# A change to a kernel

A Trainium2 kernel in raw Bass. Each change is traced through the code before it is run; then its result is given, and at the end why.

## The inputs

From the reference program:

~~~python
D_MODEL = 1024
BATCH = 1
SEQ = 512
DEPTH = 2
GRID_W = 64
CTX_LEN = 256
MLA_HEADS = 8
MLA_NOPE = 64
MLA_ROPE = 32
MLA_V = 64
MLA_QK = MLA_NOPE + MLA_ROPE
MLA_WIDTH = MLA_HEADS * MLA_V
Q_RANK = 256
KV_RANK = 128
SC_WIDTH = 256
SC_K = 3
CF_WIDTH = 256
CF_K = 31
D_MIX = MLA_WIDTH + SC_WIDTH + CF_WIDTH
IN_SPLITS = (Q_RANK, KV_RANK, MLA_ROPE, MLA_WIDTH, SC_WIDTH, SC_WIDTH, SC_WIDTH, SC_WIDTH, 2 * CF_WIDTH, CF_WIDTH)
D_IN = Q_RANK + KV_RANK + MLA_ROPE + MLA_WIDTH + 4 * SC_WIDTH + 3 * CF_WIDTH
ROPE_THETA = 10000.0
Q_BLOCK = 128
EPS = 1e-6
LN_EPS = 1e-5
DEPTH_2 = 1
HEAD_DIM = 64
N_HEADS_DIL = 8
N_HEADS_FOX = 8
D_DIL = N_HEADS_DIL * HEAD_DIM
D_FOX = N_HEADS_FOX * HEAD_DIM
D_MIX_2 = D_DIL + D_FOX
D_IN_2 = 3 * D_DIL + 3 * D_FOX + N_HEADS_FOX
DILATED_BRANCHES = ((128, 1), (512, 4), (2048, 16))
SEG = 128
BLOCK_Q = 128
N_BUCKETS = 32
MAX_DISTANCE = 2048
N_GROUPS = 4
EXPERTS_PER_GROUP = 8
N_EXPERTS = N_GROUPS * EXPERTS_PER_GROUP
D_EXPERT = 256
def setup_inputs(seed=0):
    out = dict(first_inputs(seed))
    for name, value in second_inputs(seed + 1).items():
        if name != "x":
            out[name + "_2"] = value
    return out
def setup_inputs(seed=0):
    import zlib
    import numpy as np
    out = dict(_drawn_inputs(seed))
    spreads = {}
    factors = {'q_norm_w': 8.0,
     'kv_norm_w': 5.466,
     'q_head_norm_w': 8.0,
     'k_head_norm_w': 8.0,
     'cf_conv_b': 3.1,
     'cf_ln_w': 4.962,
     'cf_ln_b': 4.354,
     'cf_pw_b': 3.43,
     'out_norm_dil_2': 4.054,
     'out_norm_fox_2': 3.52,
     'ffn_norm_2': 3.076,
     'b_router_group_2': 8.0,
     'b_router_expert_2': 8.0,
     'final_norm_2': 2.739}
    for name, (base, spread) in spreads.items():
        noise = np.random.default_rng([zlib.crc32(name.encode()), seed]).standard_normal(out[name].shape)
        drawn = base * np.exp(spread * noise) if base else spread * noise
        out[name] = __import__('jax').numpy.asarray(drawn.astype(out[name].dtype))
    for name, factor in factors.items():
        out[name] = (out[name] * factor).astype(out[name].dtype)
    return out
~~~

## The kernel

This version passes the check below. Parts that the changes do not touch are left out, as marked.

~~~python
from contextlib import ExitStack
import numpy as np
import concourse.bass as bass
from concourse import mybir
F32 = mybir.dt.float32
F32R = mybir.dt.float32r
I32 = mybir.dt.int32
U32 = mybir.dt.uint32
ACT = mybir.ActivationFunctionType
ALU = mybir.AluOpType
AX = mybir.AxisListType
NX = 512
NC = 256
NT = NX + NC
D = 1024
# ... lines 16 to 29 left out
SMALL = {}
def _small_columns():
    at = 0
# ... lines 33 to 39 left out
class Queue:
    def __init__(self, sem):
        self.sem, self.count, self.ops = sem, 0, []
    def __call__(self, make, *after, signal=True):
        self.ops.append((_tokens(after), make, (self.sem, 1) if signal else None))
# ... lines 45 to 48 left out
    def dma(self, out, src, slot, *after):
        slot.count += 16
        self.ops.append((_tokens(after), lambda e: e.dma_start(out, src), (slot.sem, 16)))
        return (slot.sem, slot.count)
# ... lines 53 to 57 left out
    def run(self, e, ops, seen):
        for op in ops:
            if op[0] == "register":
                _, name, ap, after, top = op
# ... lines 62 to 64 left out
            if op[0] == "guard":
                _, test, body, raised = op
# ... lines 67 to 73 left out
            after, make, signal = op
# ... lines 75 to 79 left out
            if signal:
                ins.then_inc(*signal)
# ... lines 82 to 87 left out
class Buf:
    def __init__(self, ap, slot=None):
        self.ap, self.free, self.slot, self.was = ap, [], slot, None
class Ring:
    def __init__(self, bufs):
        self.bufs = list(bufs)
    def take(self):
        b = self.bufs.pop(0)
        assert b.free is not None, "taken before its last readers are known"
        b.was, b.free = b.free, None
        self.bufs.append(b)
        return b
    def hold(self):
        b = self.take()
        self.bufs.remove(b)
        return b
    def release(self, b):
        self.bufs.append(b)
# ... lines 106 to 115 left out
def plan(items, base, end):
    rng = np.random.default_rng(0)
    order = sorted(items, key=lambda x: (-(x[3] - x[2]), -x[1]))
    weight = {x[0]: float(i) for i, x in enumerate(order)}
    for _ in range(20000):
        placed = []
        for name, size, a, b in sorted(items, key=lambda x: weight[x[0]]):
            size = (size + 31) // 32 * 32
            spans = sorted((o, o + s) for _, o, s, p, q in placed if not (q < a or b < p))
            at = base
            for lo, hi in spans:
                if at + size <= lo:
                    break
                at = max(at, hi)
# ... lines 130 to 138 left out
def setup(nc, ctx, dram):
    K = Ctx()
    K.nc, K.d = nc, dram
    sem = lambda name: ctx.enter_context(nc.semaphore(name))
    K.pe, K.act, K.dve, K.pool, K.sp = (Queue(sem(n)) for n in ("s_pe", "s_act", "s_dve", "s_pool", "s_sp"))
    K.slot = lambda name: Slot(sem(name))
    kb = 1024
    row = NT * 4
# ... lines 147 to 157 left out
    for l, a in ((0, 0), (1, 50)):
# ... lines 159 to 161 left out
        items += [
            (f"hxh{l}", 16 * kb, a if l == 0 else 42, a + 24), (f"hxl{l}", 16 * kb, a if l == 0 else 42, a + 24),
            (f"hch{l}", 8 * kb, a if l == 0 else 44, a + (24 if l == 0 else 10)), (f"hcl{l}", 8 * kb, a if l == 0 else 44, a + (24 if l == 0 else 10)),
            (f"cqw{l}", 3 * row, a + 10, a + 20), (f"krT{l}", row, a + 10, a + 10), (f"krN{l}", 6 * 32 * 4, a + 10, a + 20),
            (f"wkr{l}", 1024, a + 10, a + 10), (f"wkrh{l}", 1024, a + 10, a + 10), (f"wkrl{l}", 1024, a + 10, a + 10),
            (f"wuq{l}", 6 * kb, a + 10, a + 20), (f"wukv{l}", 4 * kb, a + 10, a + 20), (f"pw{l}", 2 * kb, a + 10, a + 24),
# ... lines 168 to 171 left out
            (f"qT{l}", 4 * r, a + 30, a + 30), (f"kT{l}", 4 * row, a + 30, a + 30),
            (f"P{l}", 4 * row, a + 30, a + 30), (f"PTa{l}", 12 * kb, a + 30, a + 30), (f"PTb{l}", 6 * kb, a + 30, a + 30),
            (f"PTc{l}", 4 * kb if l == 0 else 32, a + 30, a + 30), (f"og{l}", 3 * kb, a + 30, a + 30),
            (f"wo{l}", 48 * kb, a + 40, a + 42),
            (f"yax{l}", 16 * kb, a + 30, a + 40 + 2 * l), (f"ysx{l}", 8 * kb, a + 20, a + 40 + 2 * l), (f"ypx{l}", 8 * kb, a + 24, a + 40 + 2 * l),
        ]
        if l == 0:
            items += [("yac0", 8 * kb, 30, 42), ("ysc0", 4 * kb, 20, 42), ("ypc0", 4 * kb, 24, 42)]
    items += [
        ("small2", 4 * SMALL2["n"], 0, 199), ("xN", 16 * kb, 100, 199), ("hh2", 16 * kb, 92, 113), ("hl2", 16 * kb, 92, 113),
        ("wf", 256, 92, 110), ("wfh", 256, 92, 110), ("wfl", 256, 92, 110),
        ("tmpf", 4 * 2 * kb, 110, 130), ("fC", 2 * kb, 110, 120), ("self", 4 * kb, 110, 110), ("sel", 4 * kb, 110, 120),
        ("vdil", 8 * kb, 100, 113), ("vfox", 8 * kb, 100, 120), ("q2", 8 * kb, 110, 120), ("k2", 8 * kb, 110, 120),
        ("tab", 3 * 2 * kb, 110, 113), ("lnn", 2 * kb, 110, 113), ("tri", 2 * kb, 110, 120),
        ("P2", 6 * 2 * kb, 110, 120), ("PT2", 16 * kb, 110, 120),
# ... lines 187 to 194 stand in the diff
    base = 16512
    K.at = plan(items, base, 229344)
    def sb(name, shape, dt=F32, where=None, skip=0):
        return nc.alloc_sbuf_tensor_at(name, shape, dt, offset=K.at[where or name] + skip)
    K.sb = sb
    return K
class Weights:
    def __init__(self, K, srcs):
        self.K, self.srcs, self.done = K, srcs, []
        self.raw = [Buf(K.sb(f"raw{i}", [128, 1024], F32, "raw", 4096 * i), K.slot(f"s_raw{i}")) for i in range(2)]
        self.hi = [Buf(K.sb(f"whi{i}", [128, 1024], F32R, "whi", 4096 * i)) for i in range(2)]
        self.lo = [Buf(K.sb(f"wlo{i}", [128, 1024], F32R, "wlo", 4096 * i)) for i in range(2)]
        self.loaded, self.limit, self.place = [], len(srcs), {}
        self.load()
        self.load()
    def load(self):
        i = len(self.loaded)
        if i < len(self.srcs):
            b = self.raw[i % 2]
            self.loaded.append(self.K.sp.dma(b.ap[:, :], self.srcs[i], b.slot, b.free))
    def split(self):
        K, i = self.K, len(self.done)
# ... lines 217 to 220 left out
        t_hi = K.act(lambda e: e.activation(hi.ap[:, :], raw.ap[:, :], ACT.Copy), self.loaded[i], hi.free)
        t_lo = K.pool(lambda e: e.tensor_tensor(lo.ap[:, :], raw.ap[:, :], hi.ap[:, :].bitcast(F32), ALU.subtract),
                      self.loaded[i], t_hi, lo.free)
        raw.free = [t_hi, t_lo]
        hi.free = lo.free = None
# ... lines 226 to 231 left out
    def release(self, i, tok):
        hi, lo, _, _ = self.done[i]
        hi.free = lo.free = [tok]
# ... lines 235 to 237 left out
    def add(self, steps, rate, wait=0):
# ... lines 239 to 252 left out
        self.hi, self.lo, self.t_hi, self.t_lo = hi, lo, t_hi, t_lo
def mm3(K, dst, ws, xs, gap=None, order=None):
    tok = None
    order = order or list(range(len(ws)))
# ... lines 257 to 269 left out
    hi, lo, t_hi, t_lo = w
# ... lines 271 to 274 left out
    sb = K.sb
    K.ident = sb("ident", [128, 128])
    K.ones = sb("ones", [128, 128])
    K.ctab = sb("ctab", [128, 4, 32])
    K.stab = sb("stab", [128, 4, 32])
    K.small = sb("small", [128, SMALL["n"]])
    K.c2T = sb("c2T", [128, KT, 32])
    K.nhalf = sb("nhalf", [128, 16])
    K.mod = sb("mod", [128, 2, 4, KT, 2])
    K.rope_w = sb("rope_w", [128, 4, 32])
    K.rope_t = sb("rope_t", [128, 4, 4, 32])
    K.stat = sb("stat", [128, 256])
    K.modrow = sb("modrow", [128, 512])
    K.t_small = sp.dma(K.small[:, :], d["small"], K.slot("s_small"))
    K.t_ident = act.dma(K.ident[:, :], d["ident"], K.slot("s_ident"))
    K.t_ones = dve(lambda e: e.memset(K.ones[:, :], 1.0))
    K.t_nhalf = dve(lambda e: e.memset(K.nhalf[:, :], -0.5))
    t = dve(lambda e: e.memset(K.c2T[:, :, :], 0.0))
    K.t_c2 = act(lambda e: e.activation(K.c2T[:, :, 0:2],
                                        K.small[:, SMALL["c"]:SMALL["c"] + 16].rearrange("p (k v) -> p k v", v=2),
                                        ACT.Silu), K.t_small, t)
    K.psum = K.ctx.enter_context(nc.psum_tensor("ps", [128, 4096], F32))
    ps = [Buf(K.psum[:, 1024 * i:1024 * i + 1024]) for i in range(4)]
    K.ps, K.px = Ring(ps[:2]), Ring(ps[2:])
    K.s_rope = K.slot("s_rope")
    K.t_mod_read = []
    K.beside = Beside()
def fence(K):
    return [q.last() for q in (K.pe, K.act, K.dve, K.pool)]
def small(K, name, l, n, i=0, cols=1):
    at = SMALL[name] + n * l + i
    return K.small[:, at:at + cols]
def mod_columns(K, l, part, view, pairs, tok, *after):
    dve, mod = K.dve, K.mod
    for c, js in enumerate(pairs):
        b = small(K, "b_mod", l, 24, 8 * part + 4 * c, 4).unsqueeze(2).to_broadcast([128, 4, 2])
        dst = mod[:, l, part, 4 * c:4 * c + 4, :]
# ... lines 312 to 319 left out
def mod_first(K, wm, t_wm):
# ... lines 321 to 329 left out
        tok = pe(lambda e, q=q: e.transpose(s.ap[:, 512 + 128 * q:640 + 128 * q], K.modrow[:, 128 * q:128 * q + 128], K.ident[:, :]),
                 t, K.t_ident, signal=q == 3)
    K.t_mod_read = [tok]
    view = s.ap[:, 512:1024].rearrange("p (t j r) -> p t j r", t=4, j=4)
    _, t_scale = mod_columns(K, 0, 1, view, ((2,), (3,)), tok)
    t_read, t = mod_columns(K, 0, 0, view, ((0,), (1,)), tok)
    s.free = [t_read]
    K.t_mod = [[t_scale, t], None]
def mod_loads(K):
# ... lines 339 to 341 left out
    def load(j):
        if j < len(jobs):
            l, part, q = jobs[j]
            g = wg[j % 6]
            g.tok = K.sp.dma(g.ap[:, :, :], d["w_mod"][l, 2 * q:2 * q + 2, :, 1024 * part:1024 * part + 1024].rearrange("k p c -> p k c"), g.slot, g.free)
    load(0)
    load(1)
    K.mod_jobs = wg, jobs, load
def mod_rest(K, after):
    pe, act = K.pe, K.act
    wg, jobs, load = K.mod_jobs
# ... lines 353 to 357 left out
        for at, (l, part, q) in enumerate(jobs):
# ... lines 359 to 384 left out
        K.t_mod[1] = [t_done[1, 0], t_done[1, 1]]
        K.t_gate = [t_done[0, 2], t_done[1, 2]]
    return steps()
class Norm:
    def __init__(self, K, nt, d=D, eps=EPS, nk=KT, ring=None, c=0):
        self.K, self.nt, self.d, self.eps, self.nk, self.k, self.c = K, nt, d, eps, nk, 0, c
        self.ring = ring or K.px
        self.s = self.ring.hold()
    def add(self, sq, tok):
        K, k = self.K, self.k
# ... lines 395 to 401 left out
        K, n = self.K, self.nt
        t = K.dve(lambda e: e.tensor_scalar(ms, self.s.ap[:, 0:n], 1.0 / self.d, self.eps, ALU.mult, ALU.add), self.tok, *after)
        self.s.free = [t]
        self.ring.release(self.s)
        return K.pool(lambda e: e.tensor_tensor(rstd, ms, K.nhalf[:, 0:n], ALU.pow), t, K.t_nhalf)
def across(K, rstd, t_rstd, nt, diag, t_diag_free, c=0):
# ... lines 408 to 411 left out
        tok = K.pe(lambda e, g=g, i=i: e.matmul(s.ap[:, 128 * i:128 * i + 128], K.ones[:, :], g.ap, start=True, stop=True),
                   t, s.was if i == 0 else None)
        g.free = [tok]
# ... lines 415 to 418 left out
    db.free = [t]
# ... lines 420 to 459 left out
def tmp_ring(K, name, n, width=816):
    return Ring([Buf(K.sb(f"{name}_{i}", [128, width], F32, name, 4 * width * i)) for i in range(n)])
def first_layer_block(K, l, hT, wt, w0, tmps):
    pe, act, dve, pool, sp, d, px = K.pe, K.act, K.dve, K.pool, K.sp, K.d, K.px
    both = l == 0
# ... lines 465 to 468 left out
    sb = lambda name, shape, dt=F32: K.sb(name + str(l), shape, dt)
# ... lines 470 to 473 left out
    after = fence(K)
# ... lines 475 to 481 left out
        K.t_tab = [sp.dma(K.ctab[:, :, :], d["ctab"], K.slot("s_ctab")), sp.dma(K.stab[:, :, :], d["stab"], K.slot("s_stab"))]
# ... lines 483 to 491 left out
    def product(i, m=128, cols=None, pairs=None):
        s = K.ps.take()
        dst = [(s.ap[0:m, c:c + n], c // NX, 0, n) for c, n in (cols or segs)]
        ws = pairs or tile_pairs(wt.get(i), m)
        ws2 = [Pair(p.hi, p.lo, [p.t_hi, s.was], p.t_lo) for p in ws[:1]] + ws[1:]
        tok = mm3(K, dst, ws2, hT, beside.gap)
# ... lines 498 to 500 left out
    def ev_c(s, tok, name, i):
# ... lines 502 to 506 left out
        t2 = act(lambda e: e.activation(b.ap[:, 0:nn], s.ap[:, 0:nn], ACT.Square), tok, b.was)
        s.free = [t2]
# ... lines 509 to 538 left out
        s.free = b.free = [t]
# ... lines 540 to 564 left out
        buf.free = [t_hi, t_lo]
# ... lines 566 to 599 left out
    t_g = [None] * 6
    def ev_g(s, tok, name, i):
        dst = ga[:, i, :] if name == "ga" else gc[:, i, :]
        j = i if name == "ga" else 4 + i
        t_g[j] = act(lambda e: e.activation(dst, s.ap[:, 0:n_own], ACT.Silu), tok, after24)
        s.free = [t_g[j]]
# ... lines 606 to 625 left out
    def qkv():
# ... lines 627 to 637 left out
        for i in range(6):
# ... lines 639 to 673 left out
            t_r = pool(lambda e, ss=ss, rs=rs, lo=lo: e.tensor_tensor(rs[:, lo:16], ss[:, lo:16], K.nhalf[:, lo:16], ALU.pow), t, K.t_nhalf, K.st_free[i % 2])
# ... lines 675 to 698 left out
        K.free_rope = [pool.last()]
# ... lines 700 to 716 left out
        s.free = [t]
        (b0, ta), (b1, tb) = sq
        t2 = pool(lambda e: e.tensor_tensor(b1.ap[:, 0:nn], b1.ap[:, 0:nn], b0.ap[:, 0:nn], ALU.add), ta, tb)
        b0.free = [t2]
# ... lines 721 to 724 left out
        b1.free = [nz.add(b1.ap, t2)]
# ... lines 726 to 736 left out
        rb.free = [t]
# ... lines 738 to 754 left out
    for at, (name, i) in enumerate(TILES):
        if at == TILES.index(("sc_in", 0)):
            beside.drain() if both else None
# ... lines 758 to 769 left out
        s, tok = product(w0 + at, cols=all_segs if name == "ckv" else segs)
# ... lines 771 to 800 left out
    K.free_stat = fence(K)
    attention(K, l, st.qN, st.kN, st.vN, t_q, t_k, t_v, ga, t_g, yp)
    return yp
def attention(K, l, qN, kN, vN, t_q, t_k, t_v, ga, t_g, yp):
    pe, act, dve, pool = K.pe, K.act, K.dve, K.pool
    both = l == 0
    n_own = NT if both else NX
    sm = float(np.float32(QK) ** np.float32(-0.5))
    after = [pe.last(), act.last(), dve.last(), pool.last()]
    ring = lambda name, n, shape: Ring([Buf(K.sb(f"{name}{l}_{i}", [128, *shape], F32, f"{name}{l}", 4 * int(np.prod(shape)) * i)) for i in range(n)])
# ... lines 811 to 819 left out
    G = Ring([Buf(ps[:, 512 * i:512 * i + 512]) for i in range(4, 8)])
    for b in S2 + G.bufs:
        b.free = after
# ... lines 823 to 826 left out
    per = 5 if both else 4
# ... lines 828 to 833 left out
    def turn(h):
        b = h % 2
        need = heads[h - 2][2] if h >= 2 else after
        heads[h] = [[None, None], [None, None], None]
        pieces = [(1, 0), (1, 4), (0, 0)] + ([(0, 4)] if both else [])
        for which, t0 in pieces:
            src, toks, dst = ((qN, t_q, qT), (kN, t_k, kT))[which]
            w = (qs if which == 0 else small(K, "kh_w", l, 1))[0:QK, :]
            nt = 4 if t0 == 0 else 2
            s = G.take()
            for j in range(nt):
                tok = pe(lambda e, j=j, s=s, src=src, t0=t0: e.transpose(s.ap[0:QK, 128 * j:128 * j + 128], src[:, t0 + j, h, :], K.ident[:, :]),
                         toks[t0 + j], s.was if j == 0 else None, signal=j == nt - 1)
            c, n = 128 * t0, 128 * nt
            hi, lo = dst[0:QK, b, 0, c:c + n], dst[0:QK, b, 1, c:c + n]
            t_hi = act(lambda e, s=s, hi=hi, w=w, n=n: e.activation(hi, s.ap[0:QK, 0:n], ACT.Copy, scale=w), tok, need, t_qs)
            def rest(s=s, hi=hi, lo=lo, w=w, n=n, t_hi=t_hi, which=which, t0=t0):
                t_lo = dve(lambda e: e.scalar_tensor_tensor(lo, s.ap[0:QK, 0:n], w, hi.bitcast(F32), ALU.mult, ALU.subtract), t_hi, need)
                s.free = [t_lo]
                heads[h][which][t0 // 4] = (t_hi, t_lo)
            rests.append(rest)
            yield
    def scores(u):
# ... lines 857 to 874 left out
        P_ = P.take()
# ... lines 876 to 881 left out
        s.free = [t1]
# ... lines 883 to 892 left out
        P_, t, _, _, _ = Pn.pop(u)
# ... lines 894 to 899 left out
        done = []
        for n, (cols, dst) in enumerate(jobs):
# ... lines 902 to 912 left out
        P_.free = [tok]
# ... lines 914 to 931 left out
        s.free = [t]
        yh, yl = ya[i // 4]
        hi, lo = (y[:, p, c % NX:c % NX + n] for y in (yh, yl))
        t_hi = act(lambda e: e.activation(hi, b.ap[:, 0:n], ACT.Copy), t, after)
        t_lo = pool(lambda e: e.tensor_tensor(lo, b.ap[:, 0:n], hi.bitcast(F32), ALU.subtract), t, t_hi, after)
        b.free = [t_hi, t_lo]
        yp[i // 4][p] = Pair(yh[:, p, :], yl[:, p, :], t_hi, t_lo)
    for _ in turn(0):
# ... lines 940 to 968 left out
        b.free = fence(K)
def out_pass(K, l, seg, c, n, wt, w0, yp, src, dst, acc, tmps, after, last, side=None):
# ... lines 971 to 976 left out
        tok = mm3(K, [(s.ap[:, 0:n], seg, c, n)], ws, yp, None, [4, 5, 6, 7, 0, 1, 2, 3])
# ... lines 978 to 981 left out
        x, t_x, done = src(f)
# ... lines 983 to 985 left out
        s.free = [t]
# ... lines 987 to 1001 left out
    K.wt.limit = w0 + KT
def first_block(K):
    pe, act, dve, pool, sp, d, sb = K.pe, K.act, K.dve, K.pool, K.sp, K.d, K.sb
    begin(K)
    K.s_wkr, K.s_wuq, K.s_wukv, K.s_pw = (K.slot("s_" + n) for n in ("wkr", "wuq", "wukv", "pw"))
# ... lines 1007 to 1019 left out
    K.w_out = w_out
    M = K.moe = Ctx()
    M.h2d = K.nc.dram_tensor("h2d", [NX, D], F32).ap()
    M.ybuf = K.nc.dram_tensor("ybuf", [2 * NX, D], F32).ap()
# ... lines 1024 to 1083 left out
        def load(f):
            if f < KT:
                b = xr.take()
                ahead.append((b, act.dma(b.ap[:, 0:n], d["xc"][:, f, c:c + n], b.slot, b.was)))
# ... lines 1088 to 1112 left out
NE, DE = 32, 256
PAIRS, GROUPS = 16, 32
# ... lines 1115 to 1119 left out
def second_block(K, x1, t_x1, yp, out):
# ... lines 1121 to 1197 left out
    bk = K.bk
# ... lines 1199 to 1203 left out
    tri, lnn = sb("tri", [128, 512]), sb("lnn", [128, 512])
# ... lines 1205 to 1213 left out
    PT = sb("PT2", [128, 2, T2, 512])
# ... lines 1215 to 1231 left out
    def tile_product(p, which, at):
# ... lines 1233 to 1235 left out
        for c in range(4):
            for k in (2 * c, 2 * c + 1):
                for a, b, need, q in ((w[k].hi, hT[k].hi, (w[k].t_hi, hT[k].t_hi), 0), (w[k].hi, hT[k].lo, (hT[k].t_lo,), 1), (w[k].lo, hT[k].hi, (w[k].t_lo,), 2)):
                    tok = pe(lambda e, a=a, b=b, k=k, q=q: e.matmul(s.ap[:, :], a, b, start=k == 0 and q == 0, stop=k == KT - 1 and q == 2),
                             need, signal=k == KT - 1 and q == 2)
# ... lines 1241 to 1248 left out
        def rest():
# ... lines 1250 to 1262 left out
    def products():
        at = w0 + 8
# ... lines 1265 to 1271 left out
    def forget():
        fa, fb, fc = tmps.hold(), tmps.hold(), tmps.hold()
        A, B_, C_ = fa.ap[0:8, :], fb.ap[0:8, :], fc.ap[0:8, :]
# ... lines 1275 to 1280 left out
        t2 = dve(lambda e: e.tensor_scalar(C_, A, -1.0, 0.0, ALU.mult, ALU.max), fc.was)
# ... lines 1282 to 1291 left out
        t_c = act(lambda e: e.activation(fC[0:8, :], C_, ACT.Copy), t, t0)
        yield
        t1 = dve(lambda e: e.tensor_tensor(B_, C_, fC[0:8, :].bitcast(F32), ALU.subtract), t_c)
        yield
        t2 = act(lambda e: e.activation(fC[32:40, :], B_, ACT.Copy), t1, t0)
# ... lines 1297 to 1308 left out
    def scores(u):
        p, e_, i = units[u]
# ... lines 1311 to 1323 left out
        P_ = P.take()
# ... lines 1325 to 1337 left out
    def normalise(u):
        P_, t, c0, n, _ = Pn[u]
# ... lines 1340 to 1343 left out
    def turn_p(u):
        p, e_, i = units[u]
        P_, _, _, n, t = Pn[u]
# ... lines 1347 to 1350 left out
        dst = PT[:, e_, 0:i + 1, 128 * i:128 * i + 128]
        src = s.ap[:, 0:n].rearrange("p (t q) -> p t q", q=128)
        if u % 2:
            t1 = act(lambda e: e.activation(dst, src, ACT.Copy), tok, pv.t)
        else:
            t1 = dve(lambda e: e.tensor_copy(dst, src), tok, pv.t)
        s.free = [t1]
        t_pt.append(t1)
    def weigh(p):
# ... lines 1360 to 1374 left out
        def rest():
# ... lines 1376 to 1401 left out
    def split_out():
        done = fence(K)
# ... lines 1404 to 1438 left out
    for u in range(nu):
        p, e_, i = units[u]
# ... lines 1441 to 1464 left out
        if u >= 53:
            next(splits, None)
        if u >= 56:
            next(outs, None)
    weigh(HEADS - 1)()
    finish_turns()
    for _ in splits:
        pass
    for _ in outs:
        pass
    last_part(K, xN, t_x, lambda t_, c: out_product(1, t_, c), small2, t_small2)
    experts(K, xN, t_x, out)
def last_part(K, xN, t_x, product, small2, t_small2):
    pe, act, dve, pool, sp, d, sb, stat, bk = K.pe, K.act, K.dve, K.pool, K.sp, K.d, K.sb, K.stat, K.bk
    M = K.moe
    after = fence(K)
    row1, wr, rc = sb("row1", [128, D]), sb("wr", [128, KT, 36]), sb("rc", [128, RC["all"]])
    t_rows = sp.dma(row1[:, :], d["rows"][:, 0, :], K.slot("s_row1"), after)
    t_wr = sp.dma(wr[:, :, :], d["w_r"], K.slot("s_wr"), after)
    M.rc, M.t_rc = rc, sp.dma(rc[:, :], d["rc"], K.slot("s_rc"), after)
    E = M.experts = Experts(K)
    for b in E.bufs[:3]:
        b.free = after
# ... lines 1488 to 1494 stand in the diff
    t_rs, turned, M.t_h2d, t_L = [None] * T2, {}, [], [None] * T2
    def turn(t_):
        x = xT.take()
        done = []
        for c in range(2):
            s = bk.take()
            for k in range(4):
                tok = pe(lambda e, s=s, c=c, k=k: e.transpose(s.ap[:, 128 * k:128 * k + 128], xN[:, t_, 512 * c + 128 * k:512 * c + 128 * k + 128], K.ident[:, :]),
                         t_h[t_][c], s.was, signal=k == 3)
            dst, src = x.ap[:, 4 * c:4 * c + 4, :], s.ap[:, :].rearrange("p (k q) -> p k q", q=128)
            if c:
                done.append(dve(lambda e, dst=dst, src=src: e.tensor_copy(dst, src), tok, x.was))
            else:
                done.append(act(lambda e, dst=dst, src=src: e.activation(dst, src, ACT.Copy), tok, x.was))
            s.free = [done[-1]]
        turned[t_] = (x, done)
    def squares(t_):
        b = h2.take()
        t = act(lambda e: e.activation(b.ap[:, :], xN[:, t_, :], ACT.Square, accum_out=ms[:, t_:t_ + 1]), t_x[t_], b.was)
        t = dve(lambda e: e.tensor_scalar(ms[:, t_:t_ + 1], ms[:, t_:t_ + 1], 1.0 / D, EPS, ALU.mult, ALU.add), t)
        t_rs[t_] = pool(lambda e: e.tensor_tensor(rs[:, t_:t_ + 1], ms[:, t_:t_ + 1], K.nhalf[:, 0:1], ALU.pow), t)
        return b
    def logits(t_):
        x, t_xT = turned[t_]
        s = bk.take()
        for k in range(KT):
            tok = pe(lambda e, k=k: e.matmul(s.ap[:, 0:36], x.ap[:, k, :], wr[:, k, :], start=k == 0, stop=k == KT - 1), t_xT, t_wrs, s.was, signal=k == KT - 1)
        x.free = [tok]
        t_L[t_] = dve(lambda e: e.scalar_tensor_tensor(R.L[:, t_, :], s.ap[:, 0:36], rs[:, t_:t_ + 1], rc[:, RC["bias"]:RC["bias"] + 36], ALU.mult, ALU.add),
                      tok, t_rs[t_], M.t_rc)
        s.free = [t_L[t_]]
    def rows(t_, b):
        t = act(lambda e: e.activation(b.ap[:, :], xN[:, t_, :], ACT.Copy, scale=rs[:, t_:t_ + 1]), t_rs[t_])
        t = pool(lambda e: e.tensor_tensor(b.ap[:, :], b.ap[:, :], row1[:, :], ALU.mult), t, t_rows)
        M.t_h2d.append(sp.dma(M.h2d[128 * t_:128 * t_ + 128, :], b.ap[:, :], K.slot(f"s_h2{t_}"), t))
        b.free = [M.t_h2d[-1]]
    t_h = [[None, None] for _ in range(T2)]
    def both(t_, c):
        product(t_, c)
        t_h[t_][c] = t_x[t_]
    both(0, 0)
    t_wrs = dve(lambda e: e.tensor_tensor(wr[:, :, :], wr[:, :, :], small2[:, 17:25].unsqueeze(2).to_broadcast([128, KT, 36]), ALU.mult), t_wr, t_small2)
    both(0, 1)
    first = None
    for t_ in range(T2):
        b = squares(t_)
        if t_ + 1 < T2:
            both(t_ + 1, 0)
        if t_ == 2:
            R.some(first, 12)
        turn(t_)
        if t_ + 1 < T2:
            both(t_ + 1, 1)
        else:
            done = fence(K)
            for e_ in E.bufs[3:]:
                e_.free = done
            E.load(1)
        if t_ == 2:
            R.some(first, 99)
        logits(t_)
        rows(t_, b)
        if t_ == 1:
            first = R.choose(0, 2, t_L[0:2])
    E.load(1)
    inputs_of_experts(K, done)
    R.some(R.choose(2, 4, t_L[2:4]), 99)
    R.place()
class Experts:
    def __init__(self, K):
        self.K, self.n = K, 0
        self.bufs = []
        for i in range(5):
            b = Buf(None)
            b.gu = K.sb(f"we_gu{i}", [128, KT, 2 * DE], F32, f"we{i}")
            b.dn = K.sb(f"we_dn{i}", [128, 2, D], F32, f"we{i}", 16384)
            b.slots = [K.slot(f"s_gu{i}"), K.slot(f"s_dn{i}")]
            b.free = None
            self.bufs.append(b)
        self.ready = []
    def load(self, n=1):
        for _ in range(n):
            if self.n >= NE:
                return
            b = self.bufs[self.n % 5]
            free, b.free = b.free, None
            self.ready.append((b, self.K.sp.dma(b.gu[:, :, :], self.K.d["w_gu"][self.n], b.slots[0], free),
                               self.K.sp.dma(b.dn[:, :, :], self.K.d["w_dn"][self.n], b.slots[1], free)))
            self.n += 1
# ... lines 1584 to 1590 stand in the diff
        self.E4, self.key4, self.ng = new(T2, 4), new(T2, 4), new(T2, 4)
        self.M1, self.M2, self.A, self.w12 = new(T2, NE), new(T2, NE), new(T2, NE), new(T2, 2)
    def new(self, *shape, dt=None):
# ... lines 1594 to 1600 stand in the diff
            v = v.rearrange("p (a b) -> p a b", b=shape[1])
        if len(shape) == 3:
            v = v.rearrange("p (a b c) -> p a b c", b=shape[1], c=shape[2])
        return v
    def const(self, name, n):
        return self.K.moe.rc[:, RC[name]:RC[name] + n]
    def some(self, steps, n):
        for _ in range(n):
            if next(steps, self) is self:
                return
    def choose(self, a, b, t_L):
# ... lines 1612 to 1614 left out
        over = lambda v, m: v.unsqueeze(2).to_broadcast([128, v.shape[1], m])
        along = lambda v, m: v.unsqueeze(1).to_broadcast([128, m, v.shape[1]])
        m4, s4, g1, k1, v1, v2, ed, r = (cut(v) for v in (self.m4, self.s4, self.g1, self.k1, self.v1, self.v2, self.ed, self.r))
        E4, key4, ng, M1, M2, w12, A = (v[:, a:b, :] for v in (self.E4, self.key4, self.ng, self.M1, self.M2, self.w12, self.A))
        Lg, Le = self.L[:, a:b, 0:4], self.L[:, a:b, 4:36]
        t = [t_L, self.after]
        tt = lambda out, x, y, op: dve(lambda e: e.tensor_tensor(out, x, y, op), t)
        red = lambda out, x, op: dve(lambda e: e.tensor_reduce(out, x, AX.X, op), t)
        def first(v, best, desc, out, m):
# ... lines 1624 to 1648 left out
        for x in range(n):
            L8 = Le[:, x, :].rearrange("p (g j) -> p g j", j=8)
            tx = tt(L8, L8, over(key4[:, x, :], 8), ALU.mult)
            t = dve(lambda e, L8=L8, x=x: e.tensor_tensor(L8, L8, over(ng[:, x, :], 8), ALU.add), tx, t)
            yield
        t = red(v1, Le, ALU.max)
        yield
        yield from first(Le, v1, self.const("desc32", NE), M1, NE)
        t = dve(lambda e: e.scalar_tensor_tensor(Le, M1, -10 * BIG, Le, ALU.mult, ALU.add), t)
        yield
        t = red(v2, Le, ALU.max)
        yield
        yield from first(Le, v2, self.const("desc32", NE), M2, NE)
        t_a = tt(A, M1, M2, ALU.add)
        t = tt(ed, v2, v1, ALU.subtract)
        yield
        t = act(lambda e: e.activation(ed, ed, ACT.Exp), t)
        t = dve(lambda e: e.tensor_scalar(r, ed, 1.0, None, ALU.add), t)
        yield
        t = dve(lambda e: e.reciprocal(r, r), t)
        yield
        t = tt(w12[:, :, 0], g1, r, ALU.mult)
        yield
        t = tt(w12[:, :, 1], w12[:, :, 0], ed, ALU.mult)
        self.t_w = t
# ... lines 1674 to 1762 stand in the diff
        b = Buf(K.sb(f"{name}{i}", [128, *shape], F32, name, 4096 * i), K.slot(f"s_{name}{i}") if slots else None)
        b.free = after
        out.append(b)
# ... lines 1766 to 1773 stand in the diff
        self.at = [(q, len(q.ops)) for q in queues]
    def close(self, test):
        for q, start in self.at:
            body = q.ops[start:]
            del q.ops[start:]
            if not body:
                continue
            n = raises(body, q.sem)
            q.ops.append(("guard", test, body, [(q.sem, q.count - n, n)] if n else []))
def raises(ops, sem):
    n = 0
    for op in ops:
        if op[0] == "guard":
            n += sum(by for _, _, by in op[3])
        elif op[0] != "register" and op[2] and op[2][0].num == sem.num:
            n += 1
    return n
def experts(K, xN, t_x, out):
    pe, act, dve, pool, sp, d, M, sb = K.pe, K.act, K.dve, K.pool, K.sp, K.d, K.moe, K.sb
    E, bk = M.experts, K.bk
    start = fence(K) + [M.t_list]
    for q in (pe, act, dve, pool, sp):
        q.ops.append(("register", "pairs", M.ctl[0:1, 0:1], M.t_ctl, 2 ** PAIRS - 1))
# ... lines 1797 to 1804 stand in the diff
    heT = sb("heT", [128, 2, 128], F32, "he", 2048)
    t_he = [start, start]
    def gather(b, g, slot):
        t = slot.token()
        pool.ops.append((_tokens([b.was, M.t_list, M.t_h2d]), lambda e: e.indirect_dma_start(
            out=b.ap[:, :], out_offset=None, in_=M.h2d, in_offset=bass.IndirectOffsetOnAxis(ap=M.tok[:, g:g + 1], axis=0),
            bounds_check=NX - 1, oob_is_err=False), (slot.sem, 16)))
        return b, t
    def turn_x(ring, b, t):
        x = ring.take()
        for c in range(2):
            s = bk.take()
            for k in range(4):
                tok = pe(lambda e, s=s, c=c, k=k: e.transpose(s.ap[:, 128 * k:128 * k + 128], b.ap[:, 512 * c + 128 * k:512 * c + 128 * k + 128], K.ident[:, :]),
                         t, s.was, signal=k == 3)
            src = s.ap[:, :].rearrange("p (k q) -> p k q", q=128)
            if c:
                t1 = act(lambda e, src=src: e.activation(x.ap[:, 4:8, :], src, ACT.Copy), tok, x.was)
            else:
                t0 = t1 = dve(lambda e, src=src: e.tensor_copy(x.ap[:, 0:4, :], src), tok, x.was)
            s.free = [t1]
        b.free = [tok]
        return x, [t0, t1]
    def mlp(x, t_x_, ws, y, g, beside=lambda: None):
# ... lines 1829 to 1840 left out
        s2 = bk.take()
# ... lines 1842 to 1846 left out
        ts = []
# ... lines 1848 to 1868 left out
    def guarded(queues, test, body):
# ... lines 1870 to 1874 left out
        for b in bk.bufs:
# ... lines 1876 to 1881 left out
    def gather2(i):
        st = second[i] = Ctx()
        st.slots = [K.slot(f"s_second{i}_{c}") for c in range(2)]
        b = xg2.take()
        g = Guarded((pool,))
        st.x = gather(b, 2 * i + 1, st.slots[0])
        g.close(crowded(i))
    def scatter2(i, y, ts):
        g = Guarded((pool,))
        second[i].stored = scatter(y, 2 * i + 1, second[i].slots[1], ts)
        g.close(crowded(i))
    def stored2(i):
        g = Guarded((pool,))
# ... lines 1895 to 1902 stand in the diff
        y = Y.take()
        ts, nxt = mlp(*nxt, ws, y, 2 * i, lambda: turn_x(XT, *firsts[i + 1]) if i + 1 < PAIRS else None)
        y.free = [scatter(y, 2 * i, y.slot, ts)]
        y2 = second[i].y = Y2.take()
        ts = guarded((pe, act, dve), crowded(i), lambda: mlp(*turn_x(XT2, *second[i].x), ws, y2, 2 * i + 1)[0])
        for w, _, _ in ws:
            w.free = [pe.last()]
        E.load(2)
        scatter2(i, y2, ts)
        if i + 4 < PAIRS:
            b = xg.take()
            firsts.append(gather(b, 2 * i + 8, b.slot))
        if i + 2 < PAIRS:
# ... lines 1916 to 1918 left out
    stored2(PAIRS - 1)
    w = Buf(None)
    w.gu, w.dn = E.bufs[0].gu, E.bufs[0].dn
    def far(n):
        after = [b.free for b in E.bufs[:1]] + [pe.last()]
        def load(e, dst, src):
            v = e.value_load(M.ctl[0:1, 2 + n:3 + n], min_val=0, max_val=NE - 1)
            return e.dma_start(dst, src[bass.ds(v, 1)].rearrange("o p k c -> (o p) k c"))
        s_far = [K.slot(f"s_far_{n}{c}") for c in range(4)]
        t = [s_.token() for s_ in s_far[0:2]]
        sp.ops.append((_tokens(after), lambda e: load(e, w.gu[:, :, :], d["w_gu"]), (s_far[0].sem, 16)))
        sp.ops.append(([], lambda e: load(e, w.dn[:, :, :], d["w_dn"]), (s_far[1].sem, 16)))
        y, b = Y2.take(), xg2.take()
        ts, _ = mlp(*turn_x(XT2, *gather(b, GROUPS + n, s_far[2])), [(w, t[0], t[1])], y, GROUPS + n)
# ... lines 1933 to 1971 left out
def host(inputs):
# ... lines 1973 to 1996 left out
    pos = np.arange(NX)
# ... lines 1998 to 2018 left out
    s2 = np.zeros((128, SMALL2["n"]), np.float32)
# ... lines 2020 to 2026 left out
    t2 = lambda c: w[:, c:c + 128].reshape(KT, 128, 128).transpose(1, 0, 2).reshape(128, 1024)
# ... lines 2028 to 2040 left out
    rc = np.zeros((128, RC["all"]), np.float32)
# ... lines 2042 to 2045 left out
    base = 256 * (e // 2) + 64 * (e % 2)
# ... lines 2047 to 2049 left out
    ids = np.zeros((128, T2, 2, 2), np.float32)
# ... lines 2051 to 2097 left out
~~~

## The check

Each version is built for the chip and then run in the instruction-level simulator with its race detector on. The run must end, and the outputs must be finite and agree with the reference within bounds. A version can fail by a data race, a semaphore race, a deadlock, NaN or inf, wrong values, a read of memory that it has not written, or a refusal by the build. The simulator fills memory that was never written with NaN and refuses most reads of bytes that still belong to an earlier tile. The race detector takes semaphore waits and drains, with what follows from them, as order. Queue order serves between TensorE's matmuls and transposes, except in the row-tile case below; on another engine it does not order a compute instruction's write after an earlier compute instruction's read, whatever the distance. It also counts as data races, when nothing orders them, two engines on one PSUM bank and 32-partition quadrant, reads included; two matmuls from different row tiles of one tiling mode into one bank and quadrant; and two Pool instructions in which different Q7 cores both read or both write the same 16 partitions, the cores being counted from each operand's start partition. A wait on an engine's compute instruction covers its earlier compute instructions. Most reads of SBUF or PSUM bytes last written under another tensor's name are refused, padding included.

## Change 1, to the kernel above

~~~diff
--- before.py
+++ after.py
@@ -187,8 +187,8 @@
         ("y2hd", 8 * kb, 110, 120), ("y2ld", 8 * kb, 110, 120), ("y2hf", 8 * kb, 110, 130), ("y2lf", 8 * kb, 110, 130),
         ("wo2d", 32 * kb, 114, 120), ("wo2f", 32 * kb, 114, 130),
         ("row1", 4 * kb, 130, 139), ("row2", 4 * kb, 140, 199), ("kept", 4 * (3 * (GROUPS + MORE) + 24), 130, 199), ("ctl", 64, 130, 199),
-        ("h2N", 8 * kb, 130, 139), ("xT", 8 * kb, 130, 139), ("wr", 8 * 36 * 4, 130, 139), ("rt", 15 * kb, 130, 139), ("rc", 4 * RC["all"], 130, 139),
-        ("xg", 4 * 4 * kb, 131, 149), ("xg2_", 2 * 4 * kb, 131, 149), ("XT", 2 * 4 * kb, 140, 149), ("XT2_", 4 * kb, 140, 149),
+        ("h2N", 16 * kb, 130, 139), ("xT", 8 * kb, 130, 139), ("wr", 8 * 36 * 4, 130, 139), ("rt", 16 * kb, 130, 139), ("rc", 4 * RC["all"], 130, 139),
+        ("xg", 4 * 4 * kb, 131, 149), ("xg2_", 2 * 4 * kb, 140, 149), ("XT", 2 * 4 * kb, 140, 149), ("XT2_", 4 * kb, 140, 149),
         ("he", 4 * kb, 140, 149), ("Y", 3 * 4 * kb, 140, 149), ("Y2_", 2 * 4 * kb, 140, 149),
         ("yin", 4 * 8 * kb, 150, 199),
     ] + [(f"we{i}", 24 * kb, 130 if i < 3 else 131, 149) for i in range(5)]
@@ -1488,7 +1488,7 @@
     E.load(3)
     R = Route(K, after)
     xT = Ring([Buf(sb(f"xT{i}", [128, KT, 128], F32, "xT", 4096 * i)) for i in range(2)])
-    h2 = Ring([Buf(sb(f"h2{i}", [128, D], F32, "h2N", 4096 * i)) for i in range(2)])
+    h2 = Ring([Buf(sb(f"h2{i}", [128, D], F32, "h2N", 4096 * i)) for i in range(T2)])
     for b in xT.bufs + h2.bufs:
         b.free = after
     ms, rs = stat[:, 48:52], stat[:, 56:60]
@@ -1584,7 +1584,7 @@
 class Route:
     def __init__(self, K, after):
         self.K, self.after, self.at = K, after, 0
-        self.rt = K.sb("rt", [128, 3840])
+        self.rt = K.sb("rt", [128, 4096])
         new = self.new
         self.L = new(T2, 36)
         self.m4, self.s4, self.g1, self.k1, self.v1, self.v2, self.ed, self.r = (new(T2) for _ in range(8))
@@ -1594,7 +1594,7 @@
         n = int(np.prod(shape))
         v = self.rt[:, self.at:self.at + n]
         self.at += n
-        assert self.at <= 3840
+        assert self.at <= 4096
         if dt:
             v = v.bitcast(dt)
         if len(shape) == 2:
@@ -1674,89 +1674,78 @@
         self.t_a = t_a
     def place(self):
         K, new, const = self.K, self.new, self.const
-        pe, act, dve, pool, M, bk = K.pe, K.act, K.dve, K.pool, K.moe, K.bk
+        pe, dve, M, bk = K.pe, K.dve, K.moe, K.bk
         over = lambda v, m: v.unsqueeze(2).to_broadcast([128, v.shape[1], m])
         along = lambda v, m: v.unsqueeze(1).to_broadcast([128, m, v.shape[1]])
         fl = lambda v: v.rearrange("p a b -> p (a b)")
         M1, M2, A, w12 = self.M1, self.M2, self.A, self.w12
-        t = self.t_a
-        tt = lambda out, x, y, op: dve(lambda e: e.tensor_tensor(out, x, y, op), t)
-        red = lambda out, x, op: dve(lambda e: e.tensor_reduce(out, x, AX.X, op), t)
-        ts = lambda out, x, s1, s2, op0, op1=None: dve(lambda e: e.tensor_scalar(out, x, s1, s2, op0, op1) if op1 else e.tensor_scalar(out, x, s1, None, op0), t)
+        tt = lambda out, x, y, op, *after: dve(lambda e: e.tensor_tensor(out, x, y, op), after)
+        red = lambda out, x, op, *after: dve(lambda e: e.tensor_reduce(out, x, AX.X, op), after)
+        ts = lambda out, x, s1, s2, op0, op1, *after: dve(lambda e: e.tensor_scalar(out, x, s1, s2, op0, op1) if op1 else e.tensor_scalar(out, x, s1, None, op0), after)
+        copy = lambda out, x, *after: dve(lambda e: e.tensor_copy(out, x), after)
         C, pos = new(T2 + 1, NE), new(T2, NE)
         s = bk.take()
-        pe(lambda e: e.matmul(s.ap[:, 0:128], M.rc[:, RC["tri"]:RC["tri"] + 128], fl(A), start=True, stop=True), t, s.was, signal=False)
+        pe(lambda e: e.matmul(s.ap[:, 0:128], M.rc[:, RC["tri"]:RC["tri"] + 128], fl(A), start=True, stop=True), self.t_a, s.was, signal=False)
         tok = pe(lambda e: e.matmul(s.ap[:, 128:256], K.ones[:, :], fl(A), start=True, stop=True))
         t = dve(lambda e: e.memset(C[:, 0, :], 0.0), self.after)
-        t = [t, tok]
         for t_ in range(T2):
-            t = tt(C[:, t_ + 1, :], C[:, t_, :], s.ap[:, 128 + NE * t_:128 + NE * t_ + NE], ALU.add)
-        t = tt(fl(pos), fl(C[:, 0:T2, :]), s.ap[:, 0:128], ALU.add)
-        s.free = [t]
-        t_pos = t
+            t = tt(C[:, t_ + 1, :], C[:, t_, :], s.ap[:, 128 + NE * t_:128 + NE * t_ + NE], ALU.add, t, tok)
+        t_cnt = t
+        t_pos = tt(fl(pos), fl(C[:, 0:T2, :]), s.ap[:, 0:128], ALU.add, t)
+        s.free = [t_pos]
         cnt = C[:, T2, :]
         cmp, nb, inc, far = new(NE, 4), new(NE), new(NE), new(NE)
-        t = tt(cmp, over(cnt, 4), along(const("thr", 4), NE), ALU.is_gt)
-        t = red(nb, cmp, ALU.add)
-        t = dve(lambda e: e.tensor_tensor_scan(inc, K.ones[:, 0:NE], nb, 0.0, ALU.mult, ALU.add), t)
-        t = tt(far, inc, nb, ALU.subtract)
-        t_far = dve(lambda e: e.scalar_tensor_tensor(far, far, 128.0, const("over", NE), ALU.mult, ALU.add), t)
+        many, p16 = new(NE), new(PAIRS)
+        ctl, eq = new(2 + MORE), new(MORE, NE)
         G, H, slot, low = new(T2, NE), new(T2, NE), new(T2, 2), new(T2, 2)
-        t = t_pos
-        t = ts(fl(G), fl(pos), 63.5, 64.0, ALU.is_gt, ALU.mult)
-        t = tt(G, G, along(const("base", NE), T2), ALU.add)
-        t_g = tt(fl(G), fl(G), fl(pos), ALU.add)
-        t = t_pos
-        t = ts(fl(H), fl(pos), 127.5, None, ALU.is_gt)
-        t = [t, t_far]
-        t = tt(H, H, along(far, T2), ALU.mult)
-        t = [t, t_g]
-        t_g = tt(fl(G), fl(G), fl(H), ALU.add)
-        for c, m in enumerate((M1, M2)):
-            t = [t_g, self.t_w]
-            t = tt(fl(m), fl(m), fl(G), ALU.mult)
-            t = red(slot[:, :, c], m, ALU.add)
-            t_c = t if c == 0 else [t_c, t]
+        whole = new(T2, 2, dt=U32)
+        M.ctl = K.sb("ctl", [128, 2 + MORE], I32)
+        t1 = tt(cmp, over(cnt, 4), along(const("thr", 4), NE), ALU.is_gt, t_cnt)
+        t2 = ts(fl(G), fl(pos), 63.5, 64.0, ALU.is_gt, ALU.mult, t_pos)
+        t1 = red(nb, cmp, ALU.add, t1)
+        t2 = tt(G, G, along(const("base", NE), T2), ALU.add, t2)
+        t_inc = t1 = dve(lambda e: e.tensor_tensor_scan(inc, K.ones[:, 0:NE], nb, 0.0, ALU.mult, ALU.add), t1)
+        t2 = tt(fl(G), fl(G), fl(pos), ALU.add, t2)
+        t1 = tt(far, inc, nb, ALU.subtract, t1)
+        t3 = ts(fl(H), fl(pos), 127.5, None, ALU.is_gt, None, t_pos)
+        t1 = dve(lambda e: e.scalar_tensor_tensor(far, far, 128.0, const("over", NE), ALU.mult, ALU.add), t1)
+        t4 = ts(many, cnt, 64.5, None, ALU.is_gt, None, t_cnt)
+        t1 = tt(H, H, along(far, T2), ALU.mult, t1, t3)
+        t4 = red(p16, many.rearrange("p (a b) -> p a b", b=2), ALU.max, t4)
+        t1 = tt(fl(G), fl(G), fl(H), ALU.add, t1, t2)
+        t4 = tt(p16, p16, const("pow2", PAIRS), ALU.mult, t4)
+        t1 = tt(fl(M1), fl(M1), fl(G), ALU.mult, t1)
+        t2 = tt(fl(M2), fl(M2), fl(G), ALU.mult, t1)
+        t1 = red(slot[:, :, 0], M1, ALU.add, t1)
+        t2 = red(slot[:, :, 1], M2, ALU.add, t2)
+        t4 = red(ctl[:, 0:1], p16, ALU.add, t4)
+        t1 = copy(fl(whole), fl(slot), t1, t2)
+        t4 = [t4, copy(ctl[:, 1:2], inc[:, NE - 1:NE], t_inc)]
+        t1 = ts(fl(whole), fl(whole), 127, None, ALU.bitwise_and, None, t1)
+        t5 = tt(eq, along(inc, MORE), over(const("nth", MORE), NE), ALU.is_le, t_inc)
+        t_low = copy(fl(low), fl(whole), t1)
+        t5 = red(ctl[:, 2:2 + MORE], eq, ALU.add, t5)
+        t_hi = tt(fl(slot), fl(slot), fl(low), ALU.subtract, t_low)
+        t5 = ts(ctl[:, 2:2 + MORE], ctl[:, 2:2 + MORE], float(NE - 1), None, ALU.min, None, t5)
         g = GROUPS + MORE
-        t = t_c
-        whole = new(T2, 2, dt=U32)
-        t = dve(lambda e: e.tensor_copy(fl(whole), fl(slot)), t)
-        t = ts(fl(whole), fl(whole), 127, None, ALU.bitwise_and)
-        t = dve(lambda e: e.tensor_copy(fl(low), fl(whole)), t)
-        t_low = t
-        t_hi = tt(fl(slot), fl(slot), fl(low), ALU.subtract)
         s3 = bk.take()
-        iota, by128 = const("iota", 128), const("by128", g)
-        ones_at, what = new(2 * T2, 128), new(2 * T2, 3, g)
-        ids = const("ids", 16).rearrange("p (c w) -> p c w", w=2)
-        for j in range(2 * T2):
-            lo_j, hi_j = fl(low)[:, j:j + 1], fl(slot)[:, j:j + 1]
-            t1 = (dve if j % 3 == 2 else pool)(lambda e, j=j, lo_j=lo_j: e.tensor_scalar(ones_at[:, j, :], iota, lo_j, 1.0, ALU.is_equal, ALU.mult), t_low)
-            for w, v in enumerate((ids[:, j, 0:1], ids[:, j, 1:2], fl(w12)[:, j:j + 1])):
-                t2 = dve(lambda e, j=j, w=w, v=v, hi_j=hi_j: e.tensor_scalar(what[:, j, w, :], by128, hi_j, v, ALU.is_equal, ALU.mult), t_hi, self.t_w)
-            tok = pe(lambda e, j=j: e.matmul(s3.ap[:, 0:3 * g], ones_at[:, j, :], what[:, j, :, :].rearrange("p w g -> p (w g)"), start=j == 0, stop=j == 2 * T2 - 1),
-                     t1, t2, s3.was if j == 0 else None)
+        n = 2 * T2
+        ones_at, here, what = new(n, 128), new(n, g), new(n, 3, g)
+        ids = const("ids", 2 * n).rearrange("p (c w) -> p c w", w=2)
+        t1 = tt(ones_at, along(const("iota", 128), n), over(fl(low), 128), ALU.is_equal, t_low)
+        t2 = tt(here, along(const("by128", g), n), over(fl(slot), g), ALU.is_equal, t_hi)
+        t3 = [tt(what[:, :, w, :], here, over(v, g), ALU.mult, t2, self.t_w) for w, v in enumerate((ids[:, :, 0], ids[:, :, 1], fl(w12)))]
+        M.t_ctl = copy(M.ctl[:, :], ctl, t4, t5)
+        for j in range(n):
+            tok = pe(lambda e, j=j: e.matmul(s3.ap[:, 0:3 * g], ones_at[:, j, :], what[:, j, :, :].rearrange("p w g -> p (w g)"), start=j == 0, stop=j == n - 1),
+                     t1, t3, s3.was if j == 0 else None, signal=j == n - 1)
         kept = K.sb("kept", [128, 3 * g + 24])
         M.tok, M.row, M.w = kept[:, 0:g].bitcast(U32), kept[:, g:2 * g].bitcast(U32), kept[:, 2 * g:3 * g]
         M.tick = kept[:, 3 * g:3 * g + 24]
-        dve(lambda e: e.tensor_scalar(M.tok, s3.ap[:, 0:g], NONE, None, ALU.add), tok, self.after)
-        dve(lambda e: e.tensor_scalar(M.row, s3.ap[:, g:2 * g], NONE, None, ALU.add), tok)
-        M.t_list = dve(lambda e: e.tensor_copy(M.w, s3.ap[:, 2 * g:3 * g]), tok)
+        M.t_tok = ts(M.tok, s3.ap[:, 0:g], NONE, None, ALU.add, None, tok, self.after)
+        ts(M.row, s3.ap[:, g:2 * g], NONE, None, ALU.add, None, tok)
+        M.t_list = copy(M.w, s3.ap[:, 2 * g:3 * g], tok)
         s3.free = [M.t_list]
-        f32_, p16 = new(NE), new(PAIRS)
-        ctl, eq = new(2 + MORE), new(MORE, NE)
-        M.ctl = K.sb("ctl", [128, 2 + MORE], I32)
-        t = t_pos
-        t = ts(f32_, cnt, 64.5, None, ALU.is_gt)
-        t = red(p16, f32_.rearrange("p (a b) -> p a b", b=2), ALU.max)
-        t = tt(p16, p16, const("pow2", PAIRS), ALU.mult)
-        t = red(ctl[:, 0:1], p16, ALU.add)
-        t = [t, t_far]
-        t_1 = dve(lambda e: e.tensor_copy(ctl[:, 1:2], inc[:, NE - 1:NE]), t)
-        t = tt(eq, along(inc, MORE), over(const("nth", MORE), NE), ALU.is_le)
-        t = red(ctl[:, 2:2 + MORE], eq, ALU.add)
-        t = ts(ctl[:, 2:2 + MORE], ctl[:, 2:2 + MORE], float(NE - 1), None, ALU.min)
-        M.t_ctl = dve(lambda e: e.tensor_copy(M.ctl[:, :], ctl), t, t_1)
 def buffers(K, after, name, n, shape=(D,), slots=True):
     out = []
     for i in range(n):
@@ -1766,8 +1755,10 @@
     return Ring(out)
 def inputs_of_experts(K, after):
     M = K.moe
-    M.xg, M.xg2 = buffers(K, after, "xg", 4), buffers(K, after, "xg2_", 2, (D,), False)
-    for b in M.xg.bufs + M.xg2.bufs:
+    M.xg = buffers(K, after, "xg", 4)
+    empty(K, M.xg, after)
+def empty(K, ring, after):
+    for b in ring.bufs:
         b.free = [K.pool(lambda e, b=b: e.memset(b.ap[:, :], 0.0), after)]
 class Guarded:
     def __init__(self, queues):
@@ -1797,8 +1788,7 @@
         q.ops.append(("register", "more", M.ctl[0:1, 1:2], M.t_ctl, MORE))
     bufs = lambda *a: buffers(K, start, *a)
     M.row2 = sb("row2", [128, D])
-    M.t_row2 = act.dma(M.row2[:, :], d["rows"][:, 1, :], K.slot("s_row2"), start)
-    xg, xg2 = M.xg, M.xg2
+    xg, xg2 = M.xg, bufs("xg2_", 2, (D,), False)
     XT, XT2 = bufs("XT", 2, (KT, 128), False), bufs("XT2_", 1, (KT, 128), False)
     Y, Y2 = bufs("Y", 3), bufs("Y2_", 2, (D,), False)
     he = sb("he", [128, 512])
@@ -1895,8 +1885,10 @@
         second[i].y.free = [pool(lambda e: e.memset(M.tick[:, i:i + 1], 0.0), second[i].stored)]
         g.close(crowded(i))
     firsts = [gather(xg.take(), 2 * i, b.slot) for i, b in enumerate(list(xg.bufs))]
+    empty(K, xg2, start)
     gather2(0)
     gather2(1)
+    M.t_row2 = act.dma(M.row2[:, :], d["rows"][:, 1, :], K.slot("s_row2"), start)
     nxt = turn_x(XT, *firsts[0])
     for i in range(PAIRS):
         ws = [E.ready[2 * i], E.ready[2 * i + 1]]
~~~

### Trace

1. The hunks, in order.
- Plan: `h2N` grows from 8 to 16 KiB, `rt` from 15 to 16 KiB, and the life of `xg2_` moves from 131–149 to 140–149.
- `last_part`: the ring `h2` has `T2` buffers of 4096 bytes instead of 2.
- `Route`: `rt` is `[128, 4096]`, and the assert bound is 4096.
- `place`: helpers take explicit waits, and DVE chains are interleaved. `ones_at` is built by one DVE `tensor_tensor` instead of Pool/DVE `tensor_scalar`. `here` is new. `M.t_ctl` moves ahead of the `s3` matmuls, and only the last matmul signals.
- `inputs_of_experts`: only `xg` is made and zeroed; `empty` is new.
- `experts`: `xg2` is made with `start`; `empty(K, xg2, start)` follows `firsts`; the `row2` DMA moves behind `gather2(1)`.

2. Space. `T2` is 4, from `R.choose(2, 4, ...)` and `ms = stat[:, 48:52]`. At time 131–139 the live items in KiB are: `we` 120, `xN` 16, `h2N` 16, `xT` 8, `rt` 16, `xg` 16, `row1` 4, `wr` 1.1, plus unprinted ones. The printed sum is about 197. Before the change it was 120+16+8+8+15+16+8+4+1.1, about 196, so the growth is 1 KiB. At time 130, `we3`, `we4`, `xg` and `xg2_` are not live, `wo2f` and others are, and the growth is 9 KiB. The printed sum there is 72+32+8+8+8+16+16+8+16+4+1, about 189, against (229344−16512) = 212832 bytes, about 207.8 KiB. Lines 147–157, `SMALL2` and `RC` are left out, so the total cannot be formed. At 140–149 nothing changes.

3. `h2`. Four buffers at skips 0, 4096, 8192 and 12288 fill 16 KiB exactly. `squares(0)` to `squares(3)` each take a fresh buffer with `b.was = after`. Every buffer is written before `rows` reads it. Nothing waits on reuse any longer.

4. Does `rt` hold the new views? The constructor takes 144 + 32 + 48 + 384 + 8 = 616 columns. `place` takes C 160, pos 128, cmp 128, nb/inc/far 96, many 32, p16 16, ctl 2+MORE, eq 32·MORE, G/H 256, slot/low/whole 24 and ones_at 1024. It also takes here 8g and what 24g, with g = 32+MORE. The sum is 616+1866+1024+65·MORE = 3506+65·MORE. `MORE` is not printed. The old sum was 3250+57·MORE ≤ 3840, so MORE ≤ 10. The bound 4096 holds for MORE ≤ 9; MORE = 8 gives 4026. Any `new` call inside `choose` is unprinted. No printed line shows an overflow.

5. First chains of `place`. C row 1 waits on the memset and `tok`; rows 2 to 4 wait on the row before. `t_pos` waits on `t_cnt`, which follows `tok`. `tok` also covers the unsignalled first matmul.
- `cmp` waits on `t_cnt`, `nb` on `cmp`, `inc` on `nb`, and `far` on `t_inc`.
- G passes through three `t2` links.
- `H·far` waits on `t1, t3`, and `G+H` on `t1, t2`.
- `many`, `p16` and `ctl[:, 0:1]` are chained on `t4`.
Every read-after-write has its token.

6. The dropped wait on `self.t_w` at `M1 *= G`. Is M1 or M2 overwritten while an earlier reader is unordered? The printed readers are the masking `scalar_tensor_tensor` on `M1` and `t_a = tt(A, M1, M2, ...)`, all at or before `t_a`. The first matmul waits on `self.t_a`, and the C chain waits on `tok`. `t1` descends from that chain. A wait on an engine's compute instruction covers its earlier compute instructions, so all readers of both `choose` calls are ordered. After `t_a` the printed lines touch only `ed`, `r`, `w12`, `g1`, `v1` and `v2`. `w12` is read in `t3`, which still waits on `self.t_w`.

7. Tail chains. `whole` waits on both `slot` reductions. `slot -= low` waits on `t_low`, which descends from the copy that read `slot`, so that write-after-read is ordered. `ctl[:, 1:2]` and `eq` wait on `t_inc`. `M.t_ctl` waits on `t4` (both columns) and `t5`. `M.ctl` shares time 130 with older tensors, and its write descends from the memset that waits on `self.after`.

8. Shapes and values.
- `ones_at[p, j, c] = (iota[c] == low[p, j])`, shape (8,128), equal to the old product with 1.0.
- `here[p, j, :] = (by128 == slot_j)`.
- `what[:, :, w, :] = here · v_j`, with `ids[:, :, 0]` a step-2 view of 16 columns and `fl(w12)` 8 columns.
These match the old `ids[:, j, 0:1]` and `fl(w12)[:, j]`. All operands are SBUF on 128 partitions, and each PSUM read has one PSUM input. The matmuls j = 0 to 7 wait on `t1, t3`; `start` is set at 0 only, and `tok` comes from j = 7. The three readers of `s3` are all DVE, and `M.t_list` is the last.

9. `xg2_` with its later life. It may now overlay `h2N`, `xT`, `rt`, `rc`, `wr` or `row1`. Is the Pool memset ordered after their readers? `start = fence(K) + [M.t_list]` covers PE, ACT, DVE and Pool instructions. The `h2d` store is an SP DMA that reads `h2` buffers, and `start` holds no DMA token. However, the `firsts` gathers come earlier on the Pool queue, and each carries `_tokens([b.was, M.t_list, M.t_h2d])`. These semaphore waits on all four stores are executed before the memsets of `empty` issue. The check takes semaphore waits with what follows from them as order, so the memsets come after the stores. This is the reason for placing `empty` behind `firsts`.

10. Zeroing. Each memset covers the full `b.ap[:, :]` under the `xg2_` name, outside any guard. It sets `b.free`, which `xg2.take()` hands to `gather` as `b.was`. Rows skipped by the bounds check therefore read zero until a gather has filled them. The memsets raise `s_pool` unconditionally, so the counts hold.

11. Other tensors born at 140 and the larger `h2N`. With two buffers, stores 0 and 1 were ordered by ACT's `b.was`. Now no compute engine waits on any store before `start`.
- `XT`, `he` and `Y` are written downstream of PE transposes that wait on a `firsts` gather, which follows `M.t_h2d`.
- `XT2` and `Y2` are written downstream of the same PE stream or of a guarded gather.
- `row2` is written by `act.dma(..., start)`. Its move behind `gather2(1)` adds no ACT instruction before it, since gathers and memsets sit on Pool. ACT's earlier waits are `start` and `M.t_ctl`, and neither includes `M.t_h2d`.

12. Does `row2` overlay `h2N`? `row2` lives 140–199 and `h2N` 130–139, so `plan` allows it. The offsets depend on unprinted items and a random search. If they overlap, the ACT DMA write races the SP store's read. Earlier the exposed area was 8 KiB; now it is 16 KiB, and the layout is redrawn. `row2` has a long life and is sorted early, so it takes a low gap; `h2N` is placed later by first fit. With about 200 KiB in play, an overlap of these two is possible but not shown.

13. Weighing. No fault is certain. The DVE chains close on explicit tokens, and the arithmetic is unchanged. The riskiest new access is the `xg2` memset over the dead routing tensors, closed by `_tokens([b.was, M.t_list, M.t_h2d])` on the preceding gathers. The remaining risks are a layout-dependent race of the `row2` load with the `h2d` stores, and then a refusal for space or for the `rt` assert. The forecast is a pass.

Verdict before the run: it passes the check (chance of passing: 64 in 100).

### Result

The version failed with a data race.

~~~text
RaceCondition: Single-core race (core 0)
WRITE(row2_323) without proper synchronization with prior op READ(h20_313) that updates s_h20 to 16, but this WRITE only waited on s_h20 >= 0. Both are SDMA packets (numbered per (queue, engine) ring, over the whole run, in the order their producers registered them): prior is packets on HWDGE queue of SP (qSPDynamicHW) engines 0,1,2,3,4,5,6,7,8,9,10,11,12,13,14,15 (#153 on engine 0); current is packets on HWDGE queue of Activation (qActDynamicHW) engines 0,1,2,3,4,5,6,7,8,9,10,11,12,13,14,15 (#17 on engine 0): different DMA queues, and nothing but a waited semaphore orders packets across queue [cut]
Prior Instruction I-705 :  SP DMACopy wait:S[s_pool]>=475 out=[dt.float32@h2d_set:[[1024, 128], [1, 1024]]] in=[dt.float32@h20_313_set:[[1024, 128], [1, 1024]]] queue=qSPDynamicHW mode=Copy oob_is_err=True cce_op=AluOpType.bypass single_packet=False ant_dge_precooked=True  update:S[s_h20]+=16
Current Instruction I-13693 : ACT DMACopy wait:S[s_pool]>=485 out=[dt.float32@row2_323_set:[[1024, 128], [1, 1024]]] in=[dt.float32@in_rows_dram_set+1024:[[2048, 128], [1, 1024]]] queue=qActDynamicHW mode=Copy oob_is_err=True cce_op=AluOpType.bypass single_packet=False ant_dge_precooked=True  update:S[s_row2]+=16
~~~

## Why change 1 failed

Another version passed the same check. Against the failing version (the hunks that bear on the fault; 4 others are left out):

~~~diff
--- before.py
+++ after.py
@@ -1782,7 +1788,7 @@
 def experts(K, xN, t_x, out):
     pe, act, dve, pool, sp, d, M, sb = K.pe, K.act, K.dve, K.pool, K.sp, K.d, K.moe, K.sb
     E, bk = M.experts, K.bk
-    start = fence(K) + [M.t_list]
+    start = fence(K) + [M.t_list, M.t_h2d]
     for q in (pe, act, dve, pool, sp):
         q.ops.append(("register", "pairs", M.ctl[0:1, 0:1], M.t_ctl, 2 ** PAIRS - 1))
         q.ops.append(("register", "more", M.ctl[0:1, 1:2], M.t_ctl, MORE))
~~~

The message names the pair: the SP store `sp.dma(M.h2d[...], b.ap[:, :], K.slot(f"s_h2{t_}")...)` of `rows(0, b)` reads `h20`, and `act.dma(M.row2[:, :], d["rows"][:, 1, :], K.slot("s_row2"), start)` writes `row2`. `plan` may overlay them, since `h2N` lives 130–139 and `row2` 140–199, and the message shows it did. `start = fence(K) + [M.t_list]` holds only engine tokens. The store issues at `s_pool>=475`, the load at `s_pool>=485`, and nothing that the load waits for has waited on `s_h20`.

In the passing kernel the ring had two buffers: `squares(2)` retook `h20` with `b.was`, the token of store 0, so ACT waited for `s_h20` at 16 before its later `row2` load. With `range(T2)` no buffer is retaken and that wait is gone. Stores 2 and 3 read the same two buffers there with no such wait, so the gap was already open. That kernel passed, so its layout likely kept `row2` off both buffers, and the redrawn layout exposed the gap.

The rule is in the message: only a waited semaphore orders packets across DMA queues. The Trainium skill, "DMA: Bandwidth & Descriptors", agrees that a dependent DMA must be issued after the earlier one's completion semaphore. So a chip is exposed too: a late store would copy `row2` data into `h2d`.

The repair `start = fence(K) + [M.t_list, M.t_h2d]` makes the load wait on all four stores, a real cure for any layout.

The trace in hindsight. Steps 11 and 12 found the pair, and step 13 discounted it. Step 11 states "Now no compute engine waits on any store before `start`" and that ACT's waits do not include `M.t_h2d`. Step 12 then closed with "an overlap of these two is possible but not shown", resting on "`row2` ... is sorted early, so it takes a low gap". That was assumed: `plan` loops up to 20000 times over `sorted(items, key=lambda x: weight[x[0]])`, so the first order does not settle offsets. The printed code showed a removed wait, disjoint lives and a doubled `h2N`, with no line closing the race; step 13 still named the closed `xg2` memset as riskiest.

Step 2's time-130 list adds to 189 as stated; the failing version was built and ran as far as the race, so space and the `rt` assert were no fault.

To carry over. When a ring is enlarged so that buffers are no longer retaken, list the DMA completion waits that vanish with `b.was`. If a lifetime planner may overlay those buffers, every first write of a later tensor on their bytes by a compute engine or by a DMA on another queue must be ordered after such SP stores, by the store tokens in its waits or by earlier waits that it follows from, because a fence over engine queues does not cover DMAs that none of those engines has waited for.
